# A change to a kernel

A Trainium2 kernel in raw Bass. Each change is traced through the code before it is run; then its result is given, and at the end why.

## The inputs

From the reference program:

~~~python
D_MODEL = 1024
BATCH = 1
SEQ = 256
DEPTH = 2
DEC_BATCH = 8
DEC_SEQ = 8
PAST_LEN = 2048
PAGE_SIZE = 128
HEAD_DIM = 128
DN_HEADS = 4
MOBA_HEADS = 4
DN_WIDTH = DN_HEADS * HEAD_DIM
MOBA_WIDTH = MOBA_HEADS * HEAD_DIM
MIX_WIDTH = DN_WIDTH + MOBA_WIDTH
DN_CONV = 4
DN_CHUNK = 64
MOBA_BLOCK = 256
MOBA_TOPK = 3
MOBA_QCHUNK = 32
SC_CONV = 3
FFN_CONV = 3
D_FF = 2816
N_ATT_LAYERS = (DEPTH + 1) // 2
N_CONV_LAYERS = DEPTH // 2
OFF_DN_QKV = 0
OFF_DN_Z = 3 * DN_WIDTH
OFF_DN_BETA = OFF_DN_Z + DN_WIDTH
OFF_DN_A = OFF_DN_BETA + DN_HEADS
OFF_MB_QKV = OFF_DN_A + DN_HEADS
IN_MIX_WIDTH = OFF_MB_QKV + 3 * MOBA_WIDTH
DEEPNORM_ALPHA = (2.0 * DEPTH) ** 0.25
DEEPNORM_BETA = (8.0 * DEPTH) ** -0.25
LN_EPS = 1e-5
NORM_EPS = 1e-6
NEG_INF = -1e30
kernel_name = "hybrid_gdn_moba_shortconv_step"
~~~

The reference program's inputs, by name, type and shape:

~~~text
x_prompt: float32 [1, 256, 1024]
x_sample: float32 [8, 8, 1024]
cache_k: float32 [1, 160, 128, 4, 128]
cache_v: float32 [1, 160, 128, 4, 128]
state_dn: float32 [1, 8, 4, 128, 128]
state_dn_conv: float32 [1, 8, 3, 1536]
state_sc_conv: float32 [1, 8, 2, 1024]
state_ffn_conv: float32 [2, 8, 2, 2816]
page_table: int32 [8, 16]
w_in_mix: float32 [1, 1024, 3592]
dn_conv_w: float32 [1, 4, 1536]
dn_a_log: float32 [1, 4]
dn_dt_bias: float32 [1, 4]
dn_norm_w: float32 [1, 128]
w_out_mix: float32 [1, 1024, 1024]
w_in_sc: float32 [1, 1024, 3072]
sc_conv_w: float32 [1, 3, 1024]
w_out_sc: float32 [1, 1024, 1024]
ln_mix_g: float32 [2, 1024]
ln_mix_b: float32 [2, 1024]
w_up: float32 [2, 1024, 5632]
ffn_conv_w: float32 [2, 3, 2816]
w_down: float32 [2, 2816, 1024]
ln_ffn_g: float32 [2, 1024]
ln_ffn_b: float32 [2, 1024]
~~~

## The kernel

This version passes the check below. Parts that the changes do not touch are left out, as marked.

~~~python
from contextlib import ExitStack
import concourse.bass as bass
from concourse import mybir
F32 = mybir.dt.float32
F32R = mybir.dt.float32r
I32 = mybir.dt.int32
ALU = mybir.AluOpType
ACT = mybir.ActivationFunctionType
AX = mybir.AxisListType
P = 128
D = 1024
KD = D // P
SEQ, NB, NT = 256, 8, 8
SMP = NB * NT
TOK = SEQ + SMP
# ... lines 16 to 22 left out
KF = DFF // P
DNW = 3 * H * HD
# ... lines 25 to 29 left out
TILES = [(0, 128), (128, 128), (256, 64)]
WD = 356
WF = 348
LD, LF = 344, 336
SLOT_MIX, SLOT_OUT, SLOT_FFN, SLOT_DOWN, SLOT_SC = 7, 2, KF // 2, 6, 6
S_MIX = 0
S_OUT = S_MIX + SLOT_MIX
# ... lines 37 to 42 left out
S_END = S_DOWN[1] + SLOT_DOWN
CREDIT = 4
PA_DN, PA_SC, PA_LMG, PA_LMB, PA_NW, PA_N = 0, 48, 72, 88, 104, 105
# ... lines 46 to 52 stand in the diff
gelu_done h_done hh_done hid_ready sc_prod
pe_step act_step dve_step pool_step
""".split()
# ... lines 56 to 59 left out
    def up(self, ins, name):
        self.made.append(name)
        assert self.names[len(self.made) - 1] == name, (name, len(self.made))
        ins.then_inc(self.sem, 1)
    def wait(self, eng, name):
        eng.wait_ge(self.sem, self.value[name])
STEPS = {
    "pe": """
xT0 xT1 xT2 xT3 xT4 xT5 xT6 xT7 parT histT ba dntail0 dntail1 dntail2 ss0 ss1 ss2 ss3 ss4 ss5 ss6 ss7 cum0 kk0 tok0
# ... lines 69 to 76 left out
xh0 xh1 xh2 xh3 xh4 xh5 xh6 xh7 par0 par1 par2 hist silu gexp dntail0 dntail1 dntail2 gln l2sq0 l2sq1 l2sq2 l2sq3
# ... lines 78 to 81 left out
sq0_6 sq0_7 msq0 lnv0 rstd0 ln0_0 lnh0_0 ln0_1 lnh0_1 ln0_2 lnh0_2 ln0_3 lnh0_3 ln0_4 lnh0_4 ln0_5 lnh0_5 ln0_6 lnh0_6
ln0_7 lnh0_7 f0_hist f0_tail0 f0_tail1 f0_tail2 f0_tail3 f0_tail4 f0_tail5 sq1_0 sq1_1 sq1_2 sq1_3 sq1_4 sq1_5 sq1_6
sq1_7 msq1 lnv1 rstd1 ln1_0 lnh1_0 ln1_1 lnh1_1 ln1_2 lnh1_2 ln1_3 lnh1_3 ln1_4 lnh1_4 ln1_5 lnh1_5 ln1_6 lnh1_6 ln1_7
# ... lines 85 to 94 stand in the diff
stS3 rowc0 foldb rowc on1 mixo mixl_done plog0 pmaxa0 pmax0 plog1 pmaxa1 pmax1 prec0 pnorm0 prec1 pnorm1 pol0 pol1 vol
r0_0 r0_1 r0_2 r0_3 r0_4 r0_5 r0_6 r0_7 mean0 vara0 var0 centred0 t2_0_0 t2_0_1 t2_0_2 t2_0_3 t2_0_4 t2_0_5
t2_0_6 t2_0_7 r1_0 r1_1 r1_2 r1_3 r1_4 r1_5 r1_6 r1_7 mean1 vara1 var1 centred1 t2_1_0 t2_1_1 t2_1_2 t2_1_3 t2_1_4
# ... lines 98 to 104 stand in the diff
const13 const14 const15 const16 const17 const18 const19 const20 const21 const22 const23 const24 const25 const26
const27 const28 const29 const30 const31 const32 const33 const34 const35 const36 const37 const38 const39 const40
const41 const42 const43 const44 const45 const46 const47 const48 const49 const50 const51 const52 const53 const54
# ... lines 108 to 115 left out
def trunk_program(nc, a, o):
    ctx = ExitStack()
    with ctx:
# ... lines 119 to 121 left out
        bank = [ctx.enter_context(nc.psum_tensor(f"bank{i}", [P, 512], F32)) for i in range(8)]
# ... lines 123 to 125 left out
        xh = sb("xh", [P, KD, TOK], F32R)
        xl = sb("xl", [P, KD, TOK], F32R)
        xres = sb("xres", [P, KD, TOK])
        par = sb("par", [P, 3, P])
        ident = sb("ident", [P, P])
# ... lines 131 to 136 left out
        mb = sb("mb", [P, 12 * TOK], stack=sA)
# ... lines 138 to 154 left out
        zsb = sb("zsb", [P, H, TOK], stack=s1)
# ... lines 156 to 158 left out
        xtok = sb("xtok", [P, 3, D], stack=s11)
        prows = sb("prows", [P, 3, P], stack=s11)
        dnrows = sb("dnrows", [64, DNW], stack=s11)
# ... lines 162 to 178 left out
        qg = sb("qg", [P, H, TOK], stack=s2)
# ... lines 180 to 217 left out
        hl = sb("hl", [P, KF, TOK], F32R)
# ... lines 219 to 221 left out
        hraw = sb("hraw", [P, 2, TOK])
        sq = sb("sq", [P, 2, TOK])
        lnt = sb("lnt", [P, 5, TOK])
        step = {e: Steps(s[f"{e}_step"], STEPS[e]) for e in ("pe", "act", "dve", "pool")}
        PE, AC, DV, PO = step["pe"], step["act"], step["dve"], step["pool"]
# ... lines 227 to 255 left out
        oT = qk3[:, 0:4, 0:TOK]
# ... lines 257 to 260 left out
        def weight(i):
            return raw[:, bass.ds(i % 2 * (KD * 512), KD * 512)].rearrange("p (k c) -> p k c", c=512)
        def vec(pack, row):
            return par[:, pack, row:row + 1]
        par2 = par[:, :, :].rearrange("p a c -> p (a c)")
# ... lines 266 to 289 left out
        def query_rows(b, at):
            return qp[:, b % 2, :].rearrange("p (h r) -> p h r", r=168)[:, :, at:at + NT]
# ... lines 292 to 297 left out
                eng.wait_ge(s[sem], value)
        last2 = acc[:, :]
        mbh = mb[:, :].rearrange("p (c w) -> p c w", w=TOK)
        CONV = [48, 48 + 3 * KF + 3 * KD]
        REL = [32, 32 + KF + KD]
        TAIL_BANK = (4, 7, 6)
        REL_SC, CONV_SC = 32 + KF, 48 + 3 * KF
        def hraw_y(t):
            return cb[0:TILES[t][1], D * t:D * t + D]
        block = ctx.enter_context(nc.Block())
        @block.sync
        def _(sp_):
            w_mix = a["w_in_mix"][0].rearrange("(k p) c -> p k c", p=P)
# ... lines 311 to 313 left out
            def slot_free(n):
                sp_.wait_ge(s["lo_done"], 2 * (n - 1))
                sp_.wait_ge(s["raw_in"], 32 * n)
# ... lines 317 to 325 stand in the diff
                    slot_free(n)
                c0 = 512 * n if n < 4 else 2056 + 512 * (n - 4)
                load_whole(n, w_mix[:, :, c0:c0 + 512])
            slot_free(S_OUT)
            load_whole(S_OUT, w_out[:, :, 0:512])
            sp_.wait_ge(s["pt_in"], 16)
            listed = {}
            def load_list(n):
                _, x = nc.values_load_multi_w_load_instructions(ptab[0:1, 4 * n:4 * n + 4], engines=[sp_.engine], min_val=0,
# ... lines 335 to 337 left out
            def load_pair(out, cache, landed, n):
                for u in range(2):
                    x = listed[2 * n + u]
                    sp_.dma_start(out[:, u, :], cache[bass.ds(x, 1)].rearrange("o p h d -> (o p) (h d)")).then_inc(s[landed], 16)
            for n in range(4 * NB + V_LAG // 2):
                if n < 4 * NB:
                    load_list(n)
                if n == 0:
                    PE.wait(sp_, "o1")
                    DV.wait(sp_, "qg2")
                if n == 1:
                    PE.wait(sp_, "stS2")
                if n == 2:
                    sp_.wait_ge(s["stores"], 16 * 7)
                if n < 4 * NB:
                    after(sp_, "kT_mm", 4 * (n - KS) + 4)
# ... lines 354 to 356 left out
                if n == V_LAG // 2:
                    PE.wait(sp_, "po1")
                for m in (2 * n - V_LAG, 2 * n - V_LAG + 1):
                    if m >= 0:
                        after(sp_, "v_lo", m - VS + 1)
                        load_pair(vpages[m % VS], a["cache_v"][0], f"v_in{m % VS}", m)
                        listed.pop(2 * m), listed.pop(2 * m + 1)
            sp_.wait_ge(s["stores"], 16 * 11)
            sp_.wait_ge(s["kT_mm"], ALL)
            sp_.wait_ge(s["v_lo"], VALL - 4)
            slot_free(S_OUT + 1)
            load_whole(S_OUT + 1, w_out[:, :, 512:1024])
            def feed_forward(layer):
                w_up = a["w_up"][layer].rearrange("(k p) c -> p k c", p=P)
                w_dn = a["w_down"][layer].rearrange("(k p) c -> p k c", p=P)
                with sp_.Fori(0, SLOT_FFN) as i:
                    slot_free(i + S_UP[layer])
                    w = weight(i + S_UP[layer])
                    sp_.dma_start(w[:, :, 0:256], w_up[:, :, bass.ds(i * 256, 256)]).then_inc(s["raw_in"], 16)
                    sp_.dma_start(w[:, :, 256:512], w_up[:, :, bass.ds(i * 256 + DFF, 256)]).then_inc(s["raw_in"], 16)
                with sp_.Fori(0, 2) as i:
# ... lines 378 to 383 left out
            with sp_.Fori(0, 4) as i:
                slot_free(i + S_SC)
                w = weight(i + S_SC)
                sp_.dma_start(w[:, :, 0:256], w_sc[:, :, bass.ds(i * 256 + D, 256)]).then_inc(s["raw_in"], 16)
                sp_.dma_start(w[:, :, 256:512], w_sc[:, :, bass.ds(i * 256 + 2 * D, 256)]).then_inc(s["raw_in"], 16)
            with sp_.Fori(0, 2) as i:
                slot_free(i + (S_SC + 4))
                load_whole(i + (S_SC + 4), w_sc[:, :, bass.ds(i * 512, 512)])
            with sp_.Fori(0, SLOT_OUT) as i:
# ... lines 393 to 398 stand in the diff
            def link(ins):
                PO.up(ins, f"const{made[0]}")
# ... lines 401 to 405 left out
            link(pool.memset(ident[:], 0.0))
            select(ident[:], [[-1, P]], 0, 1, 1.0, ALU.not_equal)
# ... lines 408 to 417 left out
            for src, pack, row, n in PAR:
                pool.dma_start(prows[row:row + n, pack, :], src).then_inc(s["params_in"], 16)
            pool.dma_start(dnrows[0:24, :], a["state_dn_conv"][0].rearrange("b k c -> (b k) c")).then_inc(s["hist_in"], 16)
            with nc.allow_non_contiguous_dma(reason="eight gate columns of a wide row"):
                pool.dma_start(wba[:, :, :], a["w_in_mix"][0].rearrange("(k p) c -> p k c", p=P)[:, :, 2048:2056])\
                    .then_inc(s["wba_in"], 16)
            pool.dma_start(dtal[:, 0, :], a["dn_dt_bias"][0:1, :].to_broadcast([P, H])).then_inc(s["wba_in"], 16)
            pool.dma_start(dtal[:, 1, :], a["dn_a_log"][0:1, :].to_broadcast([P, H])).then_inc(s["wba_in"], 16)
            link(pool.memset(onesD[:], 1.0 / D))
            link(pool.memset(eps6[:], NORM_EPS))
            cin3 = cin[:, :].rearrange("p (c w) -> p c w", w=WD)
            PO.up(pool.memset(cin3[:, :, 0:3], 0.0), "cin_zero")
# ... lines 430 to 434 left out
            link(pool.tensor_copy(bs[:, 0, :], ident[:]))
# ... lines 436 to 461 left out
            link(pool.tensor_scalar(ownb[:], c128[0:32, 0:120], 56.0, None, ALU.subtract))
# ... lines 463 to 470 left out
            PO.up(pool.tensor_copy(iof[:, 0:324].rearrange("p (c b s) -> p c b s", c=12, s=3),
                                   cin3[:, :, SEQ:SEQ + 99].rearrange("p c (b s) -> p c b s", s=11)[:, :, :, 0:3]), "dnlast")
            AC.wait(pool, "dntail2")
            pool.dma_start(o["dnc_p"][0, 0], dnrows[32:35, :]).then_inc(s["stores"], 16)
            pool.dma_start(o["dnc_s"][0].rearrange("b k c -> (b k) c"), dnrows[35:59, :]).then_inc(s["stores"], 16)
            pool.wait_ge(s["lo_done"], 2 * SLOT_MIX)
            for h in range(H):
                pool.dma_start(s0[:, NB * h:NB * h + NB, :], a["state_dn"][0, :, h].rearrange("b d v -> d b v"))\
                    .then_inc(s["s0_in0"], 16)
            for n, (l, t) in enumerate(INV):
                sz = TILES[t][1]
# ... lines 482 to 496 left out
            pool.dma_start(o["dn_p"][0, 0].rearrange("h d v -> d h v"), t4(spr[:, :])).then_inc(s["stores"], 16)
            for h in range(H):
                DV.wait(pool, f"stS{h}")
                pool.dma_start(o["dn_s"][0, :, h].rearrange("b d v -> d b v"), s0[:, NB * h:NB * h + NB, :])\
                    .then_inc(s["stores"], 16)
# ... lines 502 to 505 left out
            def queries_lo(b):
                pool.wait_ge(s["q_hi"], b + 1)
                pool.tensor_tensor(query_rows(b, 96), query_fp(b), query_rows(b, 32), ALU.subtract).then_inc(s["q_lo"], 1)
# ... lines 509 to 512 left out
            for kv, (op, os_) in enumerate((("k_p", "k_s"), ("v_p", "v_s"))):
                AC.wait(pool, f"kvtok{3 * kv + 2}")
                pool.dma_start(o[op][0, 0].rearrange("(t p) h d -> p t (h d)", p=P), kvtok[:, kv, 0:2, :]).then_inc(s["stores"], 16)
                pool.dma_start(o[os_][0].rearrange("b t h d -> (b t) (h d)"), kvtok[0:SMP, kv, 2, :]).then_inc(s["stores"], 16)
            for n in range(LAST_V):
                pool.wait_ge(s["v_hi"], n + 1)
                pool.tensor_tensor(vls[n % 3], vpages[n % VS], vhs[n % 3], ALU.subtract).then_inc(s["v_lo"], 1)
# ... lines 520 to 524 left out
            def accumulate(n):
                for m in range(1, KD - 2):
# ... lines 527 to 529 left out
                    PO.up(pool.tensor_tensor(lnt[:, 0, :], xres[:, 0, :] if m == 1 else lnt[:, 0, :], xres[:, m, :],
# ... lines 531 to 537 left out
            def normed_lo(n):
                for m in range(KD):
                    AC.wait(pool, f"lnh{n}_{m}")
                    PO.up(pool.tensor_tensor(xl[:, m, :], xres[:, m, :], xh[:, m, :], ALU.subtract), f"x{n}_{m}")
            cb3 = cb[:, :].rearrange("p (c w) -> p c w", w=WF)
            def history(name, src, n):
                pool.dma_start(rows[32:48, 0:P * n], src.rearrange("b k c -> (b k) c")).then_inc(s["hist_in"], 16)
                PO.up(pool.memset(cb3[:, 0:n, 0:2], 0.0), f"{name}_zero")
            def tails(name, n, op, os_):
# ... lines 547 to 554 left out
                pool.dma_start(op, rows[0:2, 0:P * n]).then_inc(s["stores"], 16)
                pool.dma_start(os_.rearrange("b k c -> (b k) c"), rows[2:18, 0:P * n]).then_inc(s["stores"], 16)
            pool.wait_ge(s["o_hi"], NB)
            pool.wait_ge(s["o_lo"], NB)
            pool.wait_ge(s["stores"], 16 * 11)
# ... lines 560 to 567 left out
            pool.wait_ge(s["stores"], 16 * 13)
# ... lines 569 to 571 left out
            history("f1", a["state_ffn_conv"][1], KF)
            accumulate(2)
            normed_lo(2)
# ... lines 575 to 595 stand in the diff
                act.wait_ge(s["chunk_done"], 4 * n + (j + 1 + CREDIT))
# ... lines 597 to 614 stand in the diff
                    evacuate(j)
                split_hi(n + 1, 0)
                for j in (2, 3):
                    chunk(n, j)
                    evacuate(j)
                split_hi(n + 1, 1)
            with act.Fori(0, 3) as i:
                def to_rows(j):
                    copy(cin[:, bass.ds((4 * i + j) * WD + 3, SEQ)], bank[j][:, 0:SEQ])
                    copy(cin[:, bass.ds((4 * i + j) * WD + 259, 88)].rearrange("p (b s) -> p b s", s=11)[:, :, 3:11],
                         bank[j][:, SEQ:TOK].rearrange("p (b t) -> p b t", t=NT)).then_inc(s["rel_act"], 1)
                mix_slot(i, to_rows)
            mix_slot(3, lambda j: act.activation(zsb[:, j, :], bank[j][:, 0:TOK], ACT.Silu).then_inc(s["rel_act"], 1))
# ... lines 628 to 631 left out
            DV.wait(act, "gx")
# ... lines 633 to 635 left out
            def to_heads(i):
                return lambda j: copy(mbh[:, 4 * i + j, :], bank[j][:, 0:TOK]).then_inc(s["rel_act"], 1)
# ... lines 638 to 645 left out
            for g in range(3):
                PE.wait(act, f"dntail{g}")
                AC.up(copy(dnrows[32:59, 512 * g:512 * g + 512], bank[4 + g][0:27, :]), f"dntail{g}")
            DV.wait(act, "gone")
# ... lines 650 to 653 left out
            split_hi(6, 0)
            act.wait_ge(s["stores"], 32)
# ... lines 656 to 662 left out
            split_hi(6, 1)
# ... lines 664 to 668 left out
            split_hi(S_OUT, 0)
            for t, (_, n) in enumerate(TILES):
# ... lines 671 to 692 left out
            for u in range(2):
                ins = copy(kq[:, 256 * u:256 * u + 256].rearrange("p (a t) -> p a t", t=NT),
# ... lines 695 to 727 left out
            def prompt(u):
# ... lines 729 to 733 left out
                if u == 3:
                    DV.wait(act, "mixo")
                    AC.up(copy(xh[:, 0:4, :], oT), "mixh_done")
                    act.wait_ge(s["stores"], 16 * 7)
# ... lines 738 to 757 left out
            def kT_hi(n):
                act.wait_ge(s["kT_mm"], n + 1)
                after(act, "s_mm", n - 2)
                copy(kTh[:, n % 3, :], bank[n % 3][:, :]).then_inc(s["kT_hi"], 1)
            def queries(b):
                act.wait_ge(s["q_fp"], b + 1)
                copy(query_rows(b, 32), query_fp(b)).then_inc(s["q_hi"], 1)
            def v_hi(n):
                act.wait_ge(s[f"v_in{n % VS}"], 32 * (n // VS + 1))
                after(act, "v_mm", n - 2)
                if n == 2:
                    act.wait_ge(s["stores"], 16 * 11)
                copy(vhs[n % 3], vpages[n % VS]).then_inc(s["v_hi"], 1)
# ... lines 771 to 780 left out
            def turned(c):
# ... lines 782 to 784 left out
                copy(pTs[0:SMP, NPG, 0, :], pTown_b).then_inc(s["pT_hi"], 1)
# ... lines 786 to 825 left out
            def norm(n, gpack, grow, bpack, brow):
# ... lines 827 to 833 left out
                for m in range(KD):
# ... lines 835 to 837 left out
                    if n < 3:
                        AC.wait(act, f"ln{n}_{m}")
                        AC.up(copy(xh[:, m, :], xres[:, m, :]), f"lnh{n}_{m}")
            cb3 = cb[:, :].rearrange("p (c w) -> p c w", w=WF)
            def history(name, n):
                PE.wait(act, f"{name}_hist")
                PO.wait(act, f"{name}_zero")
                AC.up(copy(cb3[:, 0:n, 258:338].rearrange("p c (b s) -> p c b s", s=10)[:, :, :, 0:2],
                           bank[6][:, 0:16 * n].rearrange("p (c b k) -> p c b k", c=n, b=NB)), f"{name}_hist")
            def tails(name, n, groups):
                for g in groups:
                    w = min(512, P * n - 512 * g)
                    PE.wait(act, f"{name}_tail{g}")
                    AC.up(copy(rows[0:18, 512 * g:512 * g + w], bank[TAIL_BANK[g % 3]][0:18, 0:w]), f"{name}_tail{g}")
            def feed_forward(layer):
                base = S_UP[layer]
                act.preload_act_table(ACT.Gelu)
                with act.Fori(0, SLOT_FFN) as i:
                    for j in (0, 1):
                        chunk(i + base, j)
                        copy(cb[:, bass.ds((2 * i + j) * WF + 2, SEQ)], bank[j][:, 0:SEQ])
                        copy(cb[:, bass.ds((2 * i + j) * WF + 258, 80)].rearrange("p (b s) -> p b s", s=10)[:, :, 2:10],
                             bank[j][:, SEQ:TOK].rearrange("p (b t) -> p b t", t=NT)).then_inc(s["rel_act"], 1)
                    split_hi(i + (base + 1), 0)
# ... lines 862 to 865 left out
                    for j in (0, 1):
                        act.wait_ge(s["h_done"], 2 * i + (KF * layer + j + 3))
                        copy(hh[:, bass.ds(2 * i + j, 1), :], hraw[:, j:j + 1, :]).then_inc(s["hh_done"], 1)
                    split_hi(i + (base + 1), 1)
            def down(layer, n):
                for i in range(2):
                    for k in range(3):
# ... lines 873 to 878 left out
                        if slot + 1 < S_END:
                            split_hi(slot + 1, 0)
# ... lines 881 to 883 left out
                        if slot + 1 < S_END:
                            split_hi(slot + 1, 1)
            def out_proj(base, n):
                for i in range(SLOT_OUT):
                    square(n, 4 * i)
                    square(n, 4 * i + 1)
                    split_hi(base + i + 1, 0)
                    square(n, 4 * i + 2)
                    square(n, 4 * i + 3)
                    split_hi(base + i + 1, 1)
            act.wait_ge(s["stores"], 16 * 11)
# ... lines 895 to 901 left out
            with act.Fori(0, 4) as i:
                n = i + S_SC
                for j in (0, 1):
                    chunk(n, j)
                    act.wait_ge(s["sc_prod"], 2 * i + (j + 1))
                    copy(hraw[:, j, :], bank[j][:, 0:TOK]).then_inc(s["rel_act"], 1)
                split_hi(i + (S_SC + 1), 0)
                split_hi(i + (S_SC + 1), 1)
            for n in range(S_SC + 4, S_SC + 6):
                split_hi(n + 1, 0)
                for j in range(4):
                    DV.wait(act, f"scp{4 * (n - S_SC - 4) + j}")
                    AC.up(copy(hh[:, 4 * (n - S_SC - 4) + j, :], hraw[:, j % 2, :]), f"sch{4 * (n - S_SC - 4) + j}")
                split_hi(n + 1, 1)
            tails("sc", KD, range(2))
            out_proj(S_SCO, 2)
            norm(2, 0, PA_LMG + KD, 0, PA_LMB + KD)
            history("f1", KF)
# ... lines 920 to 929 stand in the diff
                dve.wait_ge(s["hi_done"], 2 * n + (p + 1))
                dve.tensor_tensor(lo[:, p], weight(n)[:, :, 256 * p:256 * p + 256], hi[:, p], ALU.subtract)\
                   .then_inc(s["lo_done"], 1)
            def chunk(n, j):
                dve.wait_ge(s["chunk_done"], 4 * n + (j + 1 + CREDIT))
            def tt(out, a_, b_, op):
                return dve.tensor_tensor(out, a_, b_, op)
            dve.memset(spare(1), 0.0).then_inc(s["h_done"], 1)
            dve.memset(spare(1), 0.0).then_inc(s["h_done"], 1)
            dve.memset(spare(1), 0.0).then_inc(s["sc_prod"], 1)
# ... lines 940 to 951 stand in the diff
            with dve.Fori(0, 3) as i:
                for q in range(2):
                    if q == 1:
                        split_lo(i + 1, 0)
                        split_lo(i + 1, 1)
# ... lines 957 to 971 left out
            dve.wait_ge(s["wba_in"], 48)
            PE.wait(dve, "ba")
            DV.wait(dve, "gz")
            for i, at in ((B_, 0), (X_, 4)):
                dve.tensor_copy(gates[:, i, 0:8].rearrange("p (t h) -> p t h", h=H),
                                bank[7][:, 0:16].rearrange("p (t h) -> p t h", h=8)[:, :, at:at + 4])
                ins = dve.tensor_copy(gates[0:SMP, i, 8:12], bank[7][0:SMP, 16 + at:20 + at])
            DV.up(ins, "ba")
            DV.wait(dve, "ba")
            dt3 = dtal[:, 0:1, :].to_broadcast([P, 3, H])
            g3 = [gates[:, i, :].rearrange("p (t h) -> p t h", h=H) for i in range(13)]
            DV.up(tt(g3[X_], g3[X_], dt3, ALU.add), "gxa")
            DV.wait(dve, "gxa")
            DV.up(dve.scalar_tensor_tensor(out=gates[:, NX, :], in0=gates[:, X_, :], scalar=-1.0, in1=gates[:, X_, :],
                                           op0=ALU.mult, op1=ALU.min), "gx")
            split_lo(4, 0)
            split_lo(4, 1)
            AC.wait(dve, "gexp")
            dve.tensor_scalar(gates[:, L1, :], gates[:, L1, :], 1.0, None, ALU.add)
            DV.up(dve.tensor_scalar(gates[:, EB, :], gates[:, EB, :], 1.0, None, ALU.add), "gone")
            DV.wait(dve, "gone")
            DV.up(dve.reciprocal(gates[:, BETA, :], gates[:, EB, :]), "beta")
            split_lo(5, 0)
            split_lo(5, 1)
            AC.wait(dve, "gln")
            DV.up(dve.scalar_tensor_tensor(out=gates[:, X_, :], in0=gates[:, X_, :], scalar=0.0, in1=gates[:, L1, :],
                                           op0=ALU.max, op1=ALU.add), "gsp")
            DV.wait(dve, "gsp")
            DV.up(dve.scalar_tensor_tensor(out=g3[G_], in0=g3[X_], scalar=-1.0, in1=dtal[:, 1:2, :].to_broadcast([P, 3, H]),
                                           op0=ALU.mult, op1=ALU.mult), "g")
            split_lo(6, 0)
            split_lo(6, 1)
            DV.wait(dve, "g")
            PO.wait(dve, "consts")
            def cumulate(t):
                n = TILES[t][1]
                DV.up(tt(t4(spr[0:n, 0:H * n]), mid(tri(t)[0], H), last(gate(G_, t, n), n), ALU.mult), f"ug{t}")
            dve.wait_ge(s["stores"], 32)
# ... lines 1010 to 1019 left out
            for t, (_, n) in enumerate(TILES):
# ... lines 1021 to 1027 left out
                tt(t4(dsc[0][0:n, 0:H * n]), t4(gcb[0:n, 0:H * n]), last(gate(GC, t, n), n), ALU.subtract)
                DV.up(tt(gate(KD_, t, n), gate(GL, t, n), gate(GC, t, n), ALU.subtract), f"cumsb{t}")
# ... lines 1030 to 1181 left out
            def kT_lo(n):
                dve.wait_ge(s["kT_hi"], n + 1)
                tt(kTl[:, n % 3, :], bank[n % 3][:, :], kTh[:, n % 3, :], ALU.subtract).then_inc(s["kT_lo"], 1)
# ... lines 1185 to 1236 left out
            def turned(c):
                dve.wait_ge(s["pT_hi"], c + 1)
                tt(pTs[:, 0:NPG, 1, :], bank[6][:, :].rearrange("p (j r) -> p j r", r=32), pTs[:, 0:NPG, 0, :], ALU.subtract)
                tt(pTs[0:SMP, NPG, 1, :], pTown_b, pTs[0:SMP, NPG, 0, :], ALU.subtract).then_inc(s["pT_lo"], 1)
# ... lines 1241 to 1250 left out
            def v_lo(n):
                dve.wait_ge(s["v_hi"], n + 1)
                tt(vls[n % 3], vpages[n % VS], vhs[n % 3], ALU.subtract).then_inc(s["v_lo"], 1)
# ... lines 1254 to 1325 left out
            def down(layer, n):
                for i in range(2):
                    for k in range(3):
# ... lines 1329 to 1332 left out
                        if slot + 1 < S_END:
                            split_lo(slot + 1, 0)
# ... lines 1335 to 1337 left out
                        if (i, k) != (1, 2):
                            split_lo(slot + 1, 1)
# ... lines 1340 to 1351 left out
            def feed_forward(layer):
                base = S_UP[layer]
                w0 = P + PB_F if layer == 0 else 2 * P
                with dve.Fori(0, SLOT_FFN) as i:
# ... lines 1356 to 1360 left out
                    split_lo(i + (base + 1), 0)
                    for j in (0, 1):
# ... lines 1363 to 1365 left out
                        tt(hraw[:, j, SEQ:TOK].rearrange("p (b t) -> p b t", t=NT), padded(acc[:, WF * j + 258:WF * j + 338]),
                           bank[2 + j][:, SEQ:TOK].rearrange("p (b t) -> p b t", t=NT), ALU.mult).then_inc(s["h_done"], 1)
                    for j in (0, 1):
                        dve.wait_ge(s["hh_done"], 2 * i + (KF * layer + j + 1))
                        tt(hl[:, bass.ds(2 * i + j, 1), :], hraw[:, j:j + 1, :], hh[:, bass.ds(2 * i + j, 1), :], ALU.subtract)\
                            .then_inc(s["hid_ready"], 1)
                    split_lo(i + (base + 1), 1)
# ... lines 1373 to 1379 left out
            with dve.Fori(0, 4) as i:
                split_lo(i + (S_SC + 1), 0)
                for j in (0, 1):
# ... lines 1383 to 1385 left out
                    tt(cb[:, bass.ds((2 * i + j) * WF + 258, 80)].rearrange("p (b s) -> p b s", s=10)[:, :, 2:10],
                       hraw[:, j, SEQ:TOK].rearrange("p (b t) -> p b t", t=NT),
                       bank[2 + j][:, SEQ:TOK].rearrange("p (b t) -> p b t", t=NT), ALU.mult).then_inc(s["sc_prod"], 1)
                split_lo(i + (S_SC + 1), 1)
# ... lines 1390 to 1395 left out
            for i in range(2):
                n = S_SC + 4 + i
                for j in range(4):
                    m = 4 * i + j
                    if j == 2:
                        split_lo(n + 1, 0)
# ... lines 1402 to 1406 left out
                    DV.up(tt(hraw[:, m % 2, SEQ:TOK].rearrange("p (b t) -> p b t", t=NT), padded(y[:, 258:338]),
                             bank[j][:, SEQ:TOK].rearrange("p (b t) -> p b t", t=NT), ALU.mult), f"scp{m}")
                    AC.wait(dve, f"sch{m}")
                    DV.up(tt(hl[:, m, :], hraw[:, m % 2, :], hh[:, m, :], ALU.subtract), f"schl{m}")
                split_lo(n + 1, 1)
            DV.up(dve.memset(spare(1), 0.0), "sc_gated")
            out_proj(S_SCO, 2)
            norm(2, S_UP[1])
            AC.wait(dve, "f1_hist")
# ... lines 1416 to 1443 stand in the diff
            def project(n, xa, xb, nk, free, ready, k0=0, start=True, stop=True, panels=(0, 1), w0=0, ends=True):
                for p in panels:
                    pe.wait_ge(s["lo_done"], 2 * n + (p + 1))
                    for k in range(nk):
                        if p == 0:
                            ready(k0 + k)
                        for j in (2 * p, 2 * p + 1):
# ... lines 1451 to 1453 left out
                            out = bank[j][:, 0:TOK]
# ... lines 1455 to 1457 left out
                            ins = mm(out, v, xa[:, k0 + k, :], False, stop and k == nk - 1)
                            if ends and k == nk - 1:
# ... lines 1460 to 1469 stand in the diff
            PE.up(ins, "ba")
            with pe.Fori(3, 5) as i:
                mix_slot(i)
            AC.wait(pe, "par2")
            AC.wait(pe, "hist")
            PO.wait(pe, "dnlast")
            for g in range(3):
                for c in range(4):
                    ins = pe.transpose(bank[4 + g][0:27, P * c:P * c + P], iof[:, 27 * (4 * g + c):27 * (4 * g + c) + 27],
                                       ident[:, :])
# ... lines 1480 to 1488 left out
            def cumulative(t):
                n = TILES[t][1]
# ... lines 1491 to 1507 left out
            def products(t):
                n = TILES[t][1]
# ... lines 1510 to 1516 left out
            def token_major(t):
                n = TILES[t][1]
# ... lines 1519 to 1521 left out
                for h in range(H):
                    pe.transpose(kkb[0:n, P * h:P * h + P], head(4 + h, t), ident[:, :])
                for h in range(H):
                    ins = pe.transpose(qkb[0:n, P * h:P * h + P], head(8 + h, t), ident[:, :])
# ... lines 1526 to 1537 left out
            for l in range(7):
                todo = [(n, t) for n, (l_, t) in enumerate(INV) if l_ == l]
                for n, t in todo:
                    sz = TILES[t][1]
# ... lines 1542 to 1547 left out
                    for h in range(H):
                        ins = mm(bank[BK[t][0]][0:sz, sz * h:sz * h + sz], lmb[n % 2][0:sz, sz * h:sz * h + sz],
                                 ident[0:sz, 0:sz] if l == 0 else TT[t][:, sz * h:sz * h + sz])
                    PE.up(ins, f"invw{n}")
                if l == 0:
                    pe.wait_ge(s["s0_in0"], 64)
# ... lines 1554 to 1631 left out
            def kv_rows(cs):
                for i in cs:
                    at, n = TILES[i % 3]
# ... lines 1635 to 1674 left out
            def transpose(n):
                g, h = divmod(n, H)
                if h == 0:
                    pe.wait_ge(s[f"k_in{g % KS}"], 64 * (g // KS + 1))
                after(pe, "kT_lo", n - 2)
                for j in range(4):
                    ins = pe.transpose(bank[n % 3][:, P * j:P * j + P], kpages[g % KS][:, j, P * h:P * h + P], ident[:, :])
                ins.then_inc(s["kT_mm"], 1)
# ... lines 1683 to 1760 left out
            def stats(n):
                PO.wait(pe, f"accs{n}_{KD - 3}")
                mm(bank[4][:, 0:TOK], onesD[:, :], lnt[:, 0, :], True, False)
                DV.wait(pe, f"r{n}_7")
                for m in (KD - 2, KD - 1):
                    ins = mm(bank[4][:, 0:TOK], onesD[:, :], xres[:, m, :], False, m == KD - 1)
                PE.up(ins, f"mean{n}")
                PO.wait(pe, f"accq{n}_{KD - 3}")
                mm(bank[5][:, 0:TOK], onesD[:, :], lnt[:, 1, :], True, False)
                AC.wait(pe, f"sq{n}_7")
                for m in (KD - 2, KD - 1):
                    ins = mm(bank[5][:, 0:TOK], onesD[:, :], sq[:, m % 2, :], False, m == KD - 1)
                PE.up(ins, f"stat{n}")
            hist_loads = [1]
            def history(name, n):
                hist_loads[0] += 1
                pe.wait_ge(s["hist_in"], 16 * hist_loads[0])
                for c in range(n):
                    ins = pe.transpose(bank[6][:, 16 * c:16 * c + 16], rows[32:48, P * c:P * c + P], ident[32:48, 32:48])
                PE.up(ins, f"{name}_hist")
            def tails(name, n, groups):
                PO.wait(pe, f"{name}_last")
                for g in groups:
                    if g >= 3:
                        AC.wait(pe, f"{name}_tail{g - 3}")
                    for c in range(4 * g, min(n, 4 * g + 4)):
                        ins = pe.transpose(bank[TAIL_BANK[g % 3]][0:18, P * (c % 4):P * (c % 4) + P],
                                           last2[:, 18 * c:18 * c + 18], ident[:, :])
                    PE.up(ins, f"{name}_tail{g}")
            def feed_forward(layer, n):
                base = S_UP[layer]
                with pe.Fori(0, SLOT_FFN) as i:
# ... lines 1793 to 1797 left out
                    project(i + base, xh, xl, KD, free, lambda k: PO.wait(pe, f"x{n - 1}_{k}"))
# ... lines 1799 to 1817 left out
            project(S_OUT, xh, xl, 4, nothing, nothing, 4, False, True, (0,), 4)
            project(S_OUT, xh, xl, KD, nothing, nothing, panels=(1,))
            history("f0", KF)
            project(S_OUT + 1, xh, xl, KD, lambda j: DV.wait(pe, f"r0_{j}"), nothing)
# ... lines 1822 to 1824 left out
            with pe.Fori(0, 4) as i:
# ... lines 1826 to 1830 left out
                project(i + S_SC, xh, xl, KD, free, lambda k: PO.wait(pe, f"x1_{k}"))
            for i in range(2):
# ... lines 1833 to 1839 left out
                project(S_SC + 4 + i, xh, xl, KD, free, nothing)
            tails("sc", KD, range(2))
            out_proj(S_SCO, hh, hl, lambda k: DV.wait(pe, f"schl{k}"), 2, lambda j: DV.wait(pe, f"scp{4 + j}"),
# ... lines 1843 to 1851 stand in the diff
_INS = ["x_prompt", "x_sample", "cache_k", "cache_v", "state_dn", "state_dn_conv", "state_sc_conv", "state_ffn_conv",
        "page_table", "w_in_mix", "dn_conv_w", "dn_a_log", "dn_dt_bias", "dn_norm_w", "w_out_mix", "w_in_sc", "sc_conv_w",
        "w_out_sc", "ln_mix_g", "ln_mix_b", "w_up", "ffn_conv_w", "w_down", "ln_ffn_g", "ln_ffn_b"]
_OUTS = [("y_p", (1, SEQ, D)), ("y_s", (NB, NT, D)), ("k_p", (1, 1, SEQ, H, HD)), ("v_p", (1, 1, SEQ, H, HD)),
         ("k_s", (1, NB, NT, H, HD)), ("v_s", (1, NB, NT, H, HD)), ("dn_p", (1, 1, H, HD, HD)),
         ("dn_s", (1, NB, H, HD, HD)), ("dnc_p", (1, 1, 3, DNW)), ("dnc_s", (1, NB, 3, DNW)), ("scc_p", (1, 1, 2, D)),
         ("scc_s", (1, NB, 2, D)), ("ffc_p", (2, 1, 2, DFF)), ("ffc_s", (2, NB, 2, DFF))]
# ... lines 1859 to 1869 left out
~~~

## The check

Each version is built for the chip and then run in the instruction-level simulator with its race detector on. The run must end, and the outputs must be finite and agree with the reference within bounds. A version can fail by a data race, a semaphore race, a deadlock, NaN or inf, wrong values, a read of memory that it has not written, or a refusal by the build. The simulator fills memory that was never written with NaN and refuses most reads of bytes that still belong to an earlier tile. The race detector takes semaphore waits and drains, with what follows from them, as order. Queue order serves between TensorE's matmuls and transposes, except in the row-tile case below; on another engine it does not order a compute instruction's write after an earlier compute instruction's read, whatever the distance. It also counts as data races, when nothing orders them, two engines on one PSUM bank and 32-partition quadrant, reads included; two matmuls from different row tiles of one tiling mode into one bank and quadrant; and two Pool instructions in which different Q7 cores both read or both write the same 16 partitions, the cores being counted from each operand's start partition. A wait on an engine's compute instruction covers its earlier compute instructions. Most reads of SBUF or PSUM bytes last written under another tensor's name are refused, padding included.

## Change 1, to the kernel above

~~~diff
--- before.py
+++ after.py
@@ -46,7 +46,7 @@
 PB_F, PB_LFG, PB_LFB, PB_N = 0, 66, 82, 98
 PC_N = 66
 SEMS = """
-params_in xtok_in hist_in wba_in pt_in raw_in k_in0 k_in1 k_in2 v_in0 v_in1 v_in2 v_in3 v_in4 v_in5 s0_in0 stores
+params_in xleft_in xtok_in first_in hist_in wba_in pt_in raw_in k_in0 k_in1 k_in2 v_in0 v_in1 v_in2 v_in3 v_in4 v_in5 s0_in0 stores
 hi_done lo_done chunk_done rel_act conv_step
 kT_mm kT_hi kT_lo q_fp q_hi q_lo s_mm bias_hi summed biased own_mm own_biased row shifted p_exp pT_mm pT_hi pT_lo recip
 v_hi v_lo v_mm o_row o_mm o_hi o_lo
@@ -85,10 +85,10 @@
 lnh1_7 sc_hist sch0 sch1 sch2 sch3 sch4 sch5 sch6 sch7 sc_tail0 sc_tail1 sq2_0 sq2_1 sq2_2 sq2_3 sq2_4 sq2_5 sq2_6
 sq2_7 msq2 lnv2 rstd2 ln2_0 lnh2_0 ln2_1 lnh2_1 ln2_2 lnh2_2 ln2_3 lnh2_3 ln2_4 lnh2_4 ln2_5 lnh2_5 ln2_6 lnh2_6 ln2_7
 lnh2_7 f1_hist f1_tail0 f1_tail1 f1_tail2 f1_tail3 f1_tail4 f1_tail5 sq3_0 sq3_1 sq3_2 sq3_3 sq3_4 sq3_5 sq3_6 sq3_7
-msq3 lnv3 rstd3 ln3_0 ln3_1 ln3_2 ln3_3 ln3_4 ln3_5 ln3_6 ln3_7 y0 y1 y2 y3 y4 y5
+msq3 lnv3 rstd3 ln3_0 ln3_1 ln3_2 ln3_3 ln3_4 ln3_5 ln3_6 ln3_7 y1 y3 y5
 """.split(),
     "dve": """
-gz xres0 xres1 xres2 xres3 xres4 xres5 xres6 xres7 xl0 xl1 xl2 xl3 xl4 xl5 xl6 xl7 ba gxa gx gone beta gsp g ug0
+gz xl0 xres0 xl1 xres1 xl2 xres2 xl3 xres3 xl4 xl5 xl6 xl7 xres4 xres5 xres6 xres7 ba gxa gx gone beta gsp g ug0
 qknorm qkn gcl0 cumsb0 dmax0 dmat0 ug1 mask0 La0 intra0 L0 tok0 qg0 gcl1 cumsb1 dmax1 dmat1 ug2 mask1 La1 intra1 L1
 tok1 qg1 gcl2 cumsb2 dmax2 dmat2 mask2 La2 intra2 L2 tok2 qg2 inv0 inv1 inv2 rhsa2 rhs2 spread inv3 inv4 inv5 inv6 inv7 inv8
 inv9 inv10 inv11 inv12 inv13 inv14 inv15 inv16 vnm0 state0 rhsa1 rhs1 vnm1 oT2 stS0 vnm2 statea state1 stS1 vnm3 stS2
@@ -98,7 +98,7 @@
 t2_1_5 t2_1_6 t2_1_7 scp0 schl0 scp1 schl1 scp2 schl2 scp3 schl3 scp4 schl4 scp5 schl5 scp6 schl6 scp7 schl7 sc_gated
 r2_0 r2_1 r2_2 r2_3 r2_4 r2_5 r2_6 r2_7 mean2 vara2 var2 centred2 t2_2_0 t2_2_1 t2_2_2 t2_2_3 t2_2_4 t2_2_5 t2_2_6
 t2_2_7 r3_0 r3_1 r3_2 r3_3 r3_4 r3_5 r3_6 r3_7 mean3 vara3 var3 centred3 t2_3_0 t2_3_1 t2_3_2 t2_3_3 t2_3_4 t2_3_5
-t2_3_6 t2_3_7
+t2_3_6 t2_3_7 y0 y2 y4
 """.split(),
     "pool": """
 const0 const1 ident_done const2 const3 cin_zero const4 const5 const6 const7 const8 const9 const10 const11 const12
@@ -317,9 +317,13 @@
             def load_whole(n, src, nk=KD):
                 sp_.dma_start(weight(n)[:, 0:nk, :], src).then_inc(s["raw_in"], 32)
             sp_.dma_start(ptab[:, :], a["page_table"].rearrange("(a b) n -> a (b n)", a=1)).then_inc(s["pt_in"], 16)
-            sp_.dma_start(xtok[:, 0:2, :], a["x_prompt"][0].rearrange("(t p) d -> p t d", p=P)).then_inc(s["xtok_in"], 16)
-            sp_.dma_start(xtok[0:SMP, 2, :], a["x_sample"].rearrange("b t d -> (b t) d")).then_inc(s["xtok_in"], 16)
-            for n in range(SLOT_MIX):
+            for landed, x in (("xleft_in", slice(0, 512)), ("xtok_in", slice(512, D))):
+                sp_.dma_start(xtok[:, 0:2, x], a["x_prompt"][0].rearrange("(t p) d -> p t d", p=P)[:, :, x])\
+                    .then_inc(s[landed], 16)
+                sp_.dma_start(xtok[0:SMP, 2, x], a["x_sample"].rearrange("b t d -> (b t) d")[:, x]).then_inc(s[landed], 16)
+            sp_.dma_start(weight(0)[:, :, 0:256], w_mix[:, :, 0:256]).then_inc(s["first_in"], 16)
+            sp_.dma_start(weight(0)[:, :, 256:512], w_mix[:, :, 256:512]).then_inc(s["raw_in"], 32)
+            for n in range(1, SLOT_MIX):
                 if n == 1:
                     sp_.wait_ge(s["raw_in"], 32)
                 if n > 1:
@@ -393,6 +397,12 @@
                 slot_free(i + S_SCO)
                 load_whole(i + S_SCO, w_so[:, :, bass.ds(i * 512, 512)])
             feed_forward(1)
+            for i in range(6):
+                half, tile = divmod(i, 3)
+                x = slice(512 * half, 512 * half + 512)
+                (AC if i % 2 else DV).wait(sp_, f"y{i}")
+                y = o["y_p"][0, P * tile:P * tile + P, x] if tile < 2 else o["y_s"].rearrange("b t d -> (b t) d")[:, x]
+                sp_.dma_start(y, hraw_y(tile)[:, x]).then_inc(s["stores"], 16)
         @block.gpsimd
         def _(pool):
             made = [0]
@@ -575,21 +585,13 @@
             pool.wait_ge(s["stores"], 16 * 15)
             tails("f1", KF, o["ffc_p"][1, 0], o["ffc_s"][1])
             accumulate(3)
-            for t in range(3):
-                for half in range(2):
-                    AC.wait(pool, f"y{2 * t + half}")
-                cols = hraw_y(t)
-                if t < 2:
-                    pool.dma_start(o["y_p"][0, P * t:P * t + P, :], cols).then_inc(s["stores"], 16)
-                else:
-                    pool.dma_start(o["y_s"].rearrange("b t d -> (b t) d"), cols).then_inc(s["stores"], 16)
-            pool.wait_ge(s["stores"], 16 * (17 + 3))
+            pool.wait_ge(s["stores"], 16 * (17 + 6))
         @block.scalar
         def _(act):
             def copy(out, in_):
                 return act.activation(out, in_, ACT.Copy)
-            def split_hi(n, p):
-                act.wait_ge(s["raw_in"], 32 * n + 32)
+            def split_hi(n, p, landed="raw_in", count=32):
+                act.wait_ge(s[landed], 32 * n + count)
                 act.wait_ge(s["chunk_done"], 4 * n + (2 * p - 2 + CREDIT))
                 copy(hi[:, p], weight(n)[:, :, 256 * p:256 * p + 256]).then_inc(s["hi_done"], 1)
             def chunk(n, j):
@@ -597,18 +599,21 @@
             for _ in range(CREDIT):
                 act.memzero(spare(0)).then_inc(s["rel_act"], 1)
             for k in range(KD):
-                DV.wait(act, f"xres{k}")
-                AC.up(copy(xh[:, k, :], xres[:, k, :]), f"xh{k}")
-            split_hi(0, 0)
+                if k == 6:
+                    split_hi(0, 0, "first_in", 16)
+                PE.wait(act, f"xT{k}")
+                AC.up(copy(xh[:, k, :], bank[k][:, 0:TOK]), f"xh{k}")
+            split_hi(0, 1)
             for i, n in enumerate((PA_N, PB_N, PC_N)):
                 PE.wait(act, "parT")
-                AC.up(copy(par[:, i, 0:n], bank[4][:, 128 * i:128 * i + n]), f"par{i}")
+                AC.up(copy(par[:, i, 0:n], bank[4 + i][:, TOK:TOK + n]), f"par{i}")
             PE.wait(act, "histT")
             PO.wait(act, "cin_zero")
             cin3 = cin[:, :].rearrange("p (c w) -> p c w", w=WD)
-            AC.up(copy(cin3[:, :, 259:347].rearrange("p c (b s) -> p c b s", s=11)[:, :, :, 0:3],
-                       bank[5][:, 0:288].rearrange("p (c b k) -> p c b k", c=12, b=NB)), "hist")
-            split_hi(0, 1)
+            for x, c0, c1 in ((bank[7][:, TOK:TOK + 192], 0, 8), (bank[6][:, 400:496], 8, 12)):
+                ins = copy(cin3[:, c0:c1, 259:347].rearrange("p c (b s) -> p c b s", s=11)[:, :, :, 0:3],
+                           x.rearrange("p (c b k) -> p c b k", c=c1 - c0, b=NB))
+            AC.up(ins, "hist")
             def mix_slot(n, evacuate):
                 for j in (0, 1):
                     chunk(n, j)
@@ -920,10 +925,10 @@
             feed_forward(1)
             down(1, 3)
             norm(3, 1, PB_LFG + KD, 1, PB_LFB + KD)
-            for i in range(6):
-                n = TILES[i // 2][1]
+            for i in (1, 3, 5):
+                half, tile = divmod(i, 3)
                 PE.wait(act, f"yT{i}")
-                AC.up(copy(hraw_y(i // 2)[:, 512 * (i % 2):512 * (i % 2) + 512], bank[i][0:n, :]), f"y{i}")
+                AC.up(copy(hraw_y(tile)[:, 512 * half:512 * half + 512], bank[i][0:TILES[tile][1], :]), f"y{i}")
         @block.vector
         def _(dve):
             def split_lo(n, p):
@@ -940,12 +945,15 @@
             dve.memset(spare(1), 0.0).then_inc(s["sc_prod"], 1)
             DV.up(dve.memset(gates[:, :, :], 0.0), "gz")
             for k in range(KD):
+                if k == 6:
+                    split_lo(0, 0)
+                AC.wait(dve, f"xh{k}")
                 PE.wait(dve, f"xT{k}")
-                DV.up(dve.tensor_copy(xres[:, k, :], bank[k % 4][:, 0:TOK]), f"xres{k}")
-            for k in range(KD):
-                AC.wait(dve, f"xh{k}")
-                DV.up(tt(xl[:, k, :], xres[:, k, :], xh[:, k, :], ALU.subtract), f"xl{k}")
-            split_lo(0, 0)
+                DV.up(tt(xl[:, k, :], bank[k][:, 0:TOK], xh[:, k, :], ALU.subtract), f"xl{k}")
+                if k < 4:
+                    DV.up(dve.tensor_copy(xres[:, k, :], bank[k][:, 0:TOK]), f"xres{k}")
+            for k in range(4, KD):
+                DV.up(dve.tensor_copy(xres[:, k, :], bank[k][:, 0:TOK]), f"xres{k}")
             split_lo(0, 1)
             AC.wait(dve, "par2")
             AC.wait(dve, "hist")
@@ -1416,28 +1424,32 @@
             feed_forward(1)
             down(1, 3)
             norm(3, S_END)
+            for i in (0, 2, 4):
+                half, tile = divmod(i, 3)
+                PE.wait(dve, f"yT{i}")
+                DV.up(dve.tensor_copy(hraw_y(tile)[:, 512 * half:512 * half + 512], bank[i][0:TILES[tile][1], :]), f"y{i}")
         @block.tensor
         def _(pe):
             def mm(out, lhsT, rhs, start=True, stop=True, **kw):
                 return pe.matmul(out, lhsT, rhs, start=start, stop=stop, **kw)
             PO.wait(pe, "ident_done")
             PO.wait(pe, "const1")
-            pe.wait_ge(s["xtok_in"], 32)
             for k in range(KD):
-                if k >= 4:
-                    DV.wait(pe, f"xres{k - 4}")
+                if k % 4 == 0:
+                    pe.wait_ge(s["xtok_in" if k else "xleft_in"], 32)
                 for t, (at, n) in enumerate(TILES):
-                    ins = pe.transpose(bank[k % 4][:, at:at + n], xtok[0:n, t, P * k:P * k + P], ident[0:n, 0:n])
+                    ins = pe.transpose(bank[k][:, at:at + n], xtok[0:n, t, P * k:P * k + P], ident[0:n, 0:n])
                     if t == 0 and k < CREDIT:
                         ins.then_inc(s["chunk_done"], 1)
                 PE.up(ins, f"xT{k}")
             pe.wait_ge(s["params_in"], 16 * 9)
             for i, n in enumerate((PA_N, PB_N, PC_N)):
-                ins = pe.transpose(bank[4][:, 128 * i:128 * i + n], prows[0:n, i, :], ident[0:n, 0:n])
+                ins = pe.transpose(bank[4 + i][:, TOK:TOK + n], prows[0:n, i, :], ident[0:n, 0:n])
             PE.up(ins, "parT")
             pe.wait_ge(s["hist_in"], 16)
             for c in range(12):
-                ins = pe.transpose(bank[5][:, 24 * c:24 * c + 24], dnrows[0:24, P * c:P * c + P], ident[0:24, 0:24])
+                out = bank[7][:, TOK + 24 * c:TOK + 24 * c + 24] if c < 8 else bank[6][:, 208 + 24 * c:232 + 24 * c]
+                ins = pe.transpose(out, dnrows[0:24, P * c:P * c + P], ident[0:24, 0:24])
             PE.up(ins, "histT")
             def nothing(_):
                 pass
@@ -1460,10 +1472,12 @@
                                 ins.then_inc(s["chunk_done"], 1)
             def mix_slot(i, **kw):
                 project(i, xh, xl, KD, lambda j: pe.wait_ge(s["rel_act"], 4 * i + (j + 1)), lambda k: DV.wait(pe, f"xl{k}"), **kw)
+            DV.wait(pe, "xres3")
             with pe.Fori(0, 3) as i:
                 mix_slot(i)
             pe.wait_ge(s["wba_in"], 48)
             DV.wait(pe, "xres7")
+            AC.wait(pe, "hist")
             for t, (at, n) in enumerate(TILES):
                 for k in range(KD):
                     ins = mm(bank[7][0:n, 8 * t:8 * t + 8], xres[:, k, at:at + n], wba[:, k, :], k == 0, k == KD - 1)
@@ -1843,9 +1857,10 @@
                      lambda: history("f1", KF))
             feed_forward(1, 3)
             for i in range(6):
-                at, n = TILES[i // 2]
+                half, tile = divmod(i, 3)
+                at, n = TILES[tile]
                 for c in range(4):
-                    m = 4 * (i % 2) + c
+                    m = 4 * half + c
                     AC.wait(pe, f"ln3_{m}")
                     ins = pe.transpose(bank[i][0:n, P * c:P * c + P], xres[:, m, at:at + n], ident[:, :])
                 PE.up(ins, f"yT{i}")
~~~

### Trace

1. Hunks in order.
- SEMS gains `xleft_in` and `first_in`.
- ACT's step list drops y0, y2, y4. The DVE list interleaves xl and xres and gains `y0 y2 y4`.
- SP: the `xtok` loads are split by columns over two semaphores, the `weight(0)` load is split over `first_in` and `raw_in`, and the y stores move to SP as six DMAs.
- Pool: the y stores are removed and the last wait becomes `16 * (17 + 6)`.
- ACT: `split_hi` gains arguments. xh is copied from `bank[k]`, par from `bank[4 + i]` at column TOK, and hist from banks 7 and 6. The y copies are only 1, 3, 5.
- DVE: xl and xres are read from `bank[k]`, and y0, y2, y4 are added at the end.
- PE: the x transposes use eight banks with no wait for xres. Params go into banks 4, 5, 6 and hist into banks 7 and 6. New waits on `xres3` and `hist` are added, and the yT order is by half.

2. Step lists against code.
- DVE issues xl0, xres0, xl1, xres1, xl2, xres2, xl3, xres3, then xl4 to xl7, then xres4 to xres7. The list reads the same.
- ACT issues xh0 to xh7, par0 to par2, hist, and its list is unchanged there. At the end it issues y1, y3, y5; DVE issues y0, y2, y4 after the t2_3 steps.
- `Steps.up` asserts no mismatch.

3. Column bounds in PSUM (512 fp32 per bank, TOK = 320).
- Params take 320 to 425 in bank 4, 320 to 418 in bank 5 and 320 to 386 in bank 6.
- Hist c=0..7 takes 320 + 24c in bank 7, ending at 512. c=8..11 takes 208 + 24c in bank 6, so 400 to 496.
- The reads `bank[7][:, TOK:TOK + 192]` and `bank[6][:, 400:496]` match as 8 and 4 channels of 24.
- No bytes overlap x data in 0 to 319. A transpose clearing `has_written` bits leaves the neighbouring data alone.

4. First loads.
- `xleft_in` gets 16 + 16 and PE waits 32 at k=0. Columns 0 to 511 serve k=0..3. `xtok_in` gets 32 and is waited at k=4. Both thresholds are totals, so no partial count can satisfy them.
- `first_in` gets 16; `split_hi(0, 0, "first_in", 16)` waits 0 + 16. The right half raises `raw_in` by 32; `split_hi(0, 1)` waits 32. SP waits 32 before loading slot 1, so the increments stay ordered.

5. Does the startup order deadlock?
- ACT copies xh0..xh5, then panel 0, which needs chunk_done 0 + (0 - 2 + 4) = 2. The transposes of k=0, 1 supply that. Then come xh6, xh7 and panel 1 (chunk_done 4, from k=0..3).
- DVE at k=6 waits hi_done 1, which ACT raised before xh6. After xres7 it waits hi_done 2, and ACT raises that without DVE.
- PE does not wait on either engine until `DV.wait(pe, "xres3")`, after histT. No cycle appears.

6. Banks 0 to 3 between ACT, DVE and PE.
- ACT xh0 reads bank 0 after xT0. DVE reads bank 0 only after `AC.wait(dve, "xh0")`, and ACT does not return to bank 0 until chunk 0.
- PE's first projection follows `DV.wait(pe, "xres3")`, which covers xl0..xl3 and, through them, xh0..xh3. Banks 0..3 are closed by that line.

7. Banks 4 to 7: are the params transposes ordered after the x reads?
- On PE, after xT7, the only wait is `pe.wait_ge(s["params_in"], 16 * 9)`, raised by Pool's loads of `prows`. Those loads do not depend on xh or xl.
- PE then runs `pe.transpose(bank[4 + i][:, TOK:TOK + n], ...)` with i=0: a write to bank 4, all 128 partitions fed from `prows[0:105]`, output columns 320 to 424.
- ACT's reader is `AC.up(copy(xh[:, k, :], bank[k][:, 0:TOK]), f"xh{k}")` with k=4, after xT4 only. No ACT or DVE step is waited by PE here. xT4 orders the read after the x write; it says nothing about the later params write.
- The two touch the same bank and all four quadrants on different engines. The Trainium skill's page "PSUM — Partial Sum Buffer" says disjoint columns of one bank and quadrant still collide, and that the guard must be by bank, not by address.
- ACT has four earlier copies and DVE has its xl/xres pairs, so the overlap is also plausible in time: xT0..xT7 now run with no back-pressure. DVE is further behind, waiting on xh4 before `tt(xl[:, 4, :], bank[4]...)`.

8. The same question for other pairs.
- Bank 5: params i=1 against xh5, xl5, xres5. Bank 6: params i=2 and hist c=8..11 against xh6, xl6, xres6. Bank 7: hist c=0..7 against xh7, xl7, xres7. PE waits only `hist_in` 16 before hist, again a DMA count.
- ACT held panel 0 ahead of xh6, a copy of 8 x 256 elements that also waits for weights. PE can reach banks 6 and 7 well before that.

9. ACT against DVE on banks 4 to 7.
- After xh7 ACT runs panel 1, then `copy(par[:, i, 0:n], bank[4 + i]...)` after `PE.wait(act, "parT")`.
- DVE runs xres4..xres7 from banks 4..7 after xl7, whose wait is xh7. ACT's par0 waits on no DVE step: `split_hi(0, 1)` waits raw_in and chunk_done, neither raised by DVE.
- So par0 and xres4 both read bank 4 with no order. Reads by two engines count, so this is a second unordered family; hist against xres7 and xres6 is the same shape.

10. The gate matmuls.
- They write bank 7 columns 0 to 23 after `DV.wait(pe, "xres7")` and the new `AC.wait(pe, "hist")`. Both readers of bank 7 are finished by then. These waits sit after the par and hist transposes, so they do not reach back to step 7.

11. Operand legality.
- `xl` reads one PSUM input (`bank[k]`) and one SBUF input (`xh`). ACT reads PSUM. Both are allowed. Every x column is written by three transposes before xT{k}.

12. Tail.
- i=0..5 gives (half, tile) = (0,0), (0,1), (0,2), (1,0), (1,1), (1,2). PE transposes m = 4*half + c into `bank[i]`, even i goes to DVE and odd i to ACT, and banks differ per i.
- SP waits `(AC if i % 2 else DV)` for y{i} and stores 512 columns of the matching tile. Stores total 17 + 6 = 23 and Pool waits that total.
- An earlier `stores` wait of 16 * 15 precedes Pool's accumulate(3), which `stats` needs through `accs3`, so y increments come after it.

13. Weighing.
- Startup data values and counts look consistent, and no hang is seen. The unguarded accesses in step 7 hold on every schedule: the PE params write to bank 4 has no semaphore path from ACT's xh4 read or DVE's xl4 and xres4 reads. Step 9 adds ACT against DVE reads.
- The forecast is a data race, a PSUM bank conflict on banks 4 to 7 during startup, met before anything else.

Verdict before the run: it fails with a data race (chance of passing: 6 in 100).

### Result

The version failed with a data race.

~~~text
PsumBankConflict: PSUM bank conflict (core 0): PE WRITE(bank4) and the earlier Activation READ(bank4) both use PSUM bank 4, partitions 0-31, and nothing orders them: the earlier instruction is Activation instruction #9 and engine PE is only synchronized with Activation instructions through #0.
Prior Instruction I-3083 : ACT Activation wait:S[pe_step]>=5 out=[dt.float32r@xh_set+1280:[[2560, 128], [1, 320]]] in=[dt.float32@bank4_set:[[512, 128], [1, 320]], 0, 1, 0] func=ActivationFunctionType.Copy  update:S[act_step]++1
Current Instruction I-7133 :  PE Matmult wait:S[params_in]>=144 out=[dt.float32@bank4_set+320:[[512, 128], [1, 105]]] in=[dt.float32@ident_set:[[128, 105], [1, 105]], dt.float32@prows_set:[[384, 105], [1, 128]]] start_tensor_calc=True stop_tensor_calc=True is_transpose=True tile_size=(128, 128) tile_position=(0, 0) 
~~~

## Trying a fix

Step 7: Activation #9, four `memzero` plus xh0 to xh4, reads `bank4`; PE's params write waits only `params_in` 144. PE needs `xres7`, which also cures steps 8 and 9. Unlisted: hist c=8..11 write bank 6 against `par2`; waiting for `histT` orders those.

~~~diff
--- before.py
+++ after.py
@@ -606,5 +606,5 @@
             split_hi(0, 1)
             for i, n in enumerate((PA_N, PB_N, PC_N)):
-                PE.wait(act, "parT")
+                PE.wait(act, "histT")
                 AC.up(copy(par[:, i, 0:n], bank[4 + i][:, TOK:TOK + n]), f"par{i}")
             PE.wait(act, "histT")
@@ -1443,4 +1443,5 @@
                         ins.then_inc(s["chunk_done"], 1)
                 PE.up(ins, f"xT{k}")
+            DV.wait(pe, "xres7")
             pe.wait_ge(s["params_in"], 16 * 9)
             for i, n in enumerate((PA_N, PB_N, PC_N)):
~~~

`xres7` follows every DVE read of banks 4 to 7 and, through `xl7`, every `xh` copy. Waiting for `histT` puts all params and hist writes before ACT's `par` and `hist` reads, and those after `xres7`. No count changes. DVE reaches `xres7` without `parT` or `histT`, and PE reaches `histT` without `par`, so no cycle appears. The remaining risk is a fault elsewhere, in left-out lines or in the tail, hidden so far. Chance of passing: 84 in 100.

The patched version stopped with an error in the simulator.

~~~text
RuntimeError: Attempt to update semaphore #118 stores but it's being used by a software dma
~~~

### A second try, on top of the first

The run shows the bank conflict of the first try gone; a fault it hid now shows. The message names semaphore #118, `stores`, as in use by a software DMA, and refuses another update; it names no instruction. Pool's printed stores, such as `dnc_p`, `dn_p` and the `tails` outputs, all raise `stores`; the Trainium skill's page "DMA: Bandwidth & Descriptors" says that DMAs issued from Pool are software ones and those from SP hardware ones. The change moved the y stores to SP but kept `.then_inc(s["stores"], 16)`, so one semaphore serves both kinds. SP's six stores need a semaphore of their own, leaving `stores` at 17 increments of 16 and 96 for the new one. Moving them back to Pool would undo the change. The other printed DMA semaphores each have one kind of issuer.

~~~diff
--- before.py
+++ after.py
@@ -48,5 +48,5 @@
 SEMS = """
 params_in xleft_in xtok_in first_in hist_in wba_in pt_in raw_in k_in0 k_in1 k_in2 v_in0 v_in1 v_in2 v_in3 v_in4 v_in5 s0_in0 stores
-hi_done lo_done chunk_done rel_act conv_step
+hi_done lo_done chunk_done rel_act conv_step y_out
 kT_mm kT_hi kT_lo q_fp q_hi q_lo s_mm bias_hi summed biased own_mm own_biased row shifted p_exp pT_mm pT_hi pT_lo recip
 v_hi v_lo v_mm o_row o_mm o_hi o_lo
@@ -403,5 +403,5 @@
                 (AC if i % 2 else DV).wait(sp_, f"y{i}")
                 y = o["y_p"][0, P * tile:P * tile + P, x] if tile < 2 else o["y_s"].rearrange("b t d -> (b t) d")[:, x]
-                sp_.dma_start(y, hraw_y(tile)[:, x]).then_inc(s["stores"], 16)
+                sp_.dma_start(y, hraw_y(tile)[:, x]).then_inc(s["y_out"], 16)
         @block.gpsimd
         def _(pool):
@@ -586,5 +586,6 @@
             tails("f1", KF, o["ffc_p"][1, 0], o["ffc_s"][1])
             accumulate(3)
-            pool.wait_ge(s["stores"], 16 * (17 + 6))
+            pool.wait_ge(s["stores"], 16 * 17)
+            pool.wait_ge(s["y_out"], 16 * 6)
         @block.scalar
         def _(act):
~~~

`stores` is then raised only by Pool in the printed lines, and `y_out` only by SP. Pool's last waits count 17 stores and six y stores, 272 and 96, so the run still ends after every output has landed. One more semaphore is needed, and the name is new in `SEMS`, whose lines are all printed. The risk is a left-out use of `stores`, or a fault in the tail that has not been reached. Chance of passing: 88 in 100.

The patched version passed the check.

The pass confirms the order on banks 4 to 7 and a semaphore of its own for SP's y stores; it was not run on a chip. No run tested the `histT` wait alone. The patch cures both faults and keeps the change. It gives up the overlap of the params transposes with the last `xh`, `xl` and `xres` work, and of the `par` copies with the hist transposes. `DV.wait(pe, "xres3")` is now redundant.

## Why change 1 failed

The check and the PSUM page keep engines apart by bank and quadrant, so disjoint columns do not help. Before the change params had bank 4 and hist bank 5, and `DV.wait(pe, f"xres{k - 4}")` guarded the reuse of the x banks.

The first try's run shows another rule: the simulator refuses an update from elsewhere, here by SP's DMAs, of a semaphore that a software DMA uses. Before, Pool issued the y stores.

On a chip, that page measured a TensorE write against a ScalarE read at disjoint columns as `PSUM_COLLISION`, with mostly wrong reads.

The trace in hindsight. The forecast of a data race was right, and step 7 decided it, naming the reported pair.

Step 8's "PE can reach banks 6 and 7 well before that" is a timing guess; the missing order there is real by the code. Step 8 does not list hist c=8..11 against `par2` in bank 6. The second family, in step 9, was never reported by a run, but its lines are printed, and the patched version orders it.

Step 12 counts the stores rightly, yet misses that `stores` was now raised from both SP and Pool.

To carry over. When a change packs new data into the free columns of a PSUM bank that other engines still read, list each access to that bank and quadrant by another engine, reads included, and find the wait that orders each pair, one way or the other; disjoint columns give no such order, nor does the count of a DMA that waits for neither. When it moves a DMA to another engine, check who else raises its semaphore.
